# A change to a kernel

A Trainium2 kernel in Tile. Each change is traced through the code before it is run; then its result is given, and at the end why.

## The inputs

From the reference program:

~~~python
D_MODEL = 1024
BATCH = 1
SEQ = 1024
DEPTH = 2
GRID_W = 64
CTX_LEN = 256
N_ATT_HEADS = 4
ATT_HEAD_DIM = 64
ATT_V_DIM = 2 * ATT_HEAD_DIM
QK_WIDTH = N_ATT_HEADS * 2 * ATT_HEAD_DIM
ATT_WIDTH = N_ATT_HEADS * ATT_V_DIM
CONV_WIDTH = D_MODEL // 4
CONV_WIDTH_K = 3
FOURIER_WIDTH = D_MODEL // 4
FOURIER_GROUPS = 4
FOURIER_GROUP_DIM = FOURIER_WIDTH // FOURIER_GROUPS
MIX_WIDTH = ATT_WIDTH + CONV_WIDTH + FOURIER_WIDTH
IN_WIDTH = 2 * QK_WIDTH + ATT_WIDTH + 3 * CONV_WIDTH + FOURIER_WIDTH
SPLITS = (QK_WIDTH, 2 * QK_WIDTH, 2 * QK_WIDTH + ATT_WIDTH,
          2 * QK_WIDTH + ATT_WIDTH + CONV_WIDTH,
          2 * QK_WIDTH + ATT_WIDTH + 2 * CONV_WIDTH,
          2 * QK_WIDTH + ATT_WIDTH + 3 * CONV_WIDTH)
D_FF = 4 * D_MODEL
Q_BLOCK = 128
ROPE_BASE = 10000.0
LN_EPS = 1e-5
RMS_EPS = 1e-5
DEEPNORM_ALPHA = (2 * DEPTH) ** 0.25
DEEPNORM_BETA = (8 * DEPTH) ** -0.25
kernel_name = "hymba_diffattn_conv_fnet_deepnorm_trunk"
def setup_inputs(seed: int = 0) -> dict:
    key = jax.random.key(seed)
    ks = jax.random.split(key, 20)
    f32 = jnp.float32
    D = D_MODEL
    x = jax.random.normal(ks[0], (BATCH, SEQ, D), f32)
    c = jax.random.normal(ks[1], (BATCH, D), f32)
    ctx = jax.random.normal(ks[2], (BATCH, CTX_LEN, D), f32)
    c_ctx = jax.random.normal(ks[3], (D,), f32)
    w_mod = jax.random.normal(ks[4], (DEPTH, D, 6 * D), f32) * D ** -0.5
    b_mod = jax.random.normal(ks[5], (DEPTH, 6 * D), f32) * 0.02
    col_scale = jnp.ones((IN_WIDTH,), f32).at[2 * QK_WIDTH:2 * QK_WIDTH + ATT_WIDTH].set(DEEPNORM_BETA)
    w_in = jax.random.normal(ks[6], (DEPTH, D, IN_WIDTH), f32) * D ** -0.5 * col_scale
    diff_lambda = jax.random.normal(ks[7], (DEPTH, 4, ATT_HEAD_DIM), f32) * 0.1
    subln_w = 1.0 + 0.02 * jax.random.normal(ks[8], (DEPTH, ATT_V_DIM), f32)
    conv_w = jax.random.normal(ks[9], (DEPTH, CONV_WIDTH_K, CONV_WIDTH), f32) * CONV_WIDTH_K ** -0.5
    conv_b = jax.random.normal(ks[10], (DEPTH, CONV_WIDTH), f32) * 0.02
    w_out = jax.random.normal(ks[11], (DEPTH, MIX_WIDTH, D), f32) * MIX_WIDTH ** -0.5 * DEEPNORM_BETA
    ln1_g = 1.0 + 0.02 * jax.random.normal(ks[12], (DEPTH, D), f32)
    ln1_b = 0.02 * jax.random.normal(ks[13], (DEPTH, D), f32)
    w_up = jax.random.normal(ks[14], (DEPTH, D, D_FF), f32) * D ** -0.5 * DEEPNORM_BETA
    w_down = jax.random.normal(ks[15], (DEPTH, D_FF, D), f32) * D_FF ** -0.5 * DEEPNORM_BETA
    ln2_g = 1.0 + 0.02 * jax.random.normal(ks[16], (DEPTH, D), f32)
    ln2_b = 0.02 * jax.random.normal(ks[17], (DEPTH, D), f32)
    return {"x": x, "c": c, "ctx": ctx, "c_ctx": c_ctx, "w_mod": w_mod, "b_mod": b_mod,
            "w_in": w_in, "diff_lambda": diff_lambda, "subln_w": subln_w, "conv_w": conv_w,
            "conv_b": conv_b, "w_out": w_out, "ln1_g": ln1_g, "ln1_b": ln1_b, "w_up": w_up,
            "w_down": w_down, "ln2_g": ln2_g, "ln2_b": ln2_b}
def setup_inputs(seed=0):
    import zlib
    import numpy as np
    out = dict(_drawn_inputs(seed))
    spreads = {}
    factors = {'b_mod': 2.808, 'diff_lambda': 3.539, 'subln_w': 8.0, 'conv_b': 8.0}
    for name, (base, spread) in spreads.items():
        noise = np.random.default_rng([zlib.crc32(name.encode()), seed]).standard_normal(out[name].shape)
        drawn = base * np.exp(spread * noise) if base else spread * noise
        out[name] = __import__('jax').numpy.asarray(drawn.astype(out[name].dtype))
    for name, factor in factors.items():
        out[name] = (out[name] * factor).astype(out[name].dtype)
    return out
~~~

## The kernel

This version passes the check below. Parts that the changes do not touch are left out, as marked.

~~~python
import math
import numpy as np
import concourse.bacc as bacc
import concourse.bass as bass
import concourse.tile as tile
from concourse import mybir
from concourse.bass_utils import run_bass_kernel_spmd
F32 = mybir.dt.float32
F32R = mybir.dt.float32r
AF = mybir.ActivationFunctionType
ALU = mybir.AluOpType
AX = mybir.AxisListType
PSUM = bass.MemoryType.PSUM
DRAM = bass.MemoryType.DRAM
D = 1024
SEQ = 1024
CTX = 256
TOK = SEQ + CTX
DEPTH = 2
NH = 4
FF = 4096
KT = D // 128
NFF = FF // 128
ALPHA = (2 * DEPTH) ** 0.25
SCALE = 64 ** -0.5
LN_EPS = 1e-5
RMS_EPS = 1e-5
Q0, K0, U0, GB0, GC0, FB0 = 0, 4, 8, 10, 12, 14
REST = [(0, 2), (0, 3), (0, 4), (0, 5), (1, 0), (1, 1), (1, 2), (1, 3), (1, 4), (1, 5)]
NREST0 = 6
WQ = 2
BG = 4
SQ = 'scalar'
def host_layout(a):
    a = {k: np.asarray(v) for k, v in a.items()}
    xa = np.concatenate([a["x"][0], a["ctx"][0]], axis=0)
    o = {}
    o["xn"] = xa
    o["xT"] = xa.T.reshape(KT, 128, TOK)
    o["cT"] = np.stack([a["c"][0], a["c_ctx"]], 0).reshape(2, KT, 128).transpose(2, 1, 0)
    wm = a["w_mod"]
    o["wm01"] = wm[0][:, :2048].reshape(KT, 128, 2, KT, 128).transpose(3, 1, 0, 2, 4)
    o["wmr"] = np.stack([wm[l][:, c * D:(c + 1) * D].reshape(KT, 128, D).transpose(1, 0, 2)
                         for l, c in REST])
    o["bmc"] = a["b_mod"].reshape(2, 6, KT, 128).transpose(3, 0, 1, 2)
    o["bmr"] = a["b_mod"].reshape(2, 6, D)
    wi = a["w_in"]
    cols = [0, 128, 256, 384, 512, 640, 768, 896, 1536, 1664, 1792, 1920, 2048, 2176, 2304, 2432]
    o["wi"] = np.stack([np.stack([wi[l][:, c:c + 128].reshape(KT, 128, 128).transpose(1, 0, 2)
                                  for c in cols]) for l in range(2)])
    o["wv"] = wi[:, :, 1024:1536].reshape(2, KT, 128, 2, 256).transpose(0, 3, 2, 1, 4)
    o["wo"] = a["w_out"].reshape(2, KT, 128, D)
    o["wu"] = a["w_up"].reshape(2, KT, 128, NFF, 128).transpose(0, 3, 2, 1, 4)
    o["wd"] = a["w_down"].reshape(2, NFF, 128, D)
    cw = np.concatenate([a["conv_w"], a["conv_b"][:, None]], axis=1)
    o["cw"] = cw.reshape(2, 4, 2, 128).transpose(3, 0, 2, 1)
    ln = np.stack([a["ln1_g"], a["ln1_b"], a["ln2_g"], a["ln2_b"]], 1)
    o["lnr"] = ln
    o["lnc"] = ln.reshape(2, 4, KT, 128).transpose(3, 0, 1, 2)
    o["sub"] = a["subln_w"].T
    o["dl"] = a["diff_lambda"].reshape(1, 512)
    return {k: np.ascontiguousarray(v) for k, v in o.items()}
def const_arrays():
    o = {}
# ... lines 65 to 70 left out
    d = p % 64
    ang = (pos[d // 32] * inv[d % 16][:, None]).astype(np.float32).astype(np.float64)
    o["rc"] = np.cos(ang)
    o["rs"] = np.sin(ang) * np.where(d % 32 < 16, -1.0, 1.0)[:, None]
    i = np.arange(64)
    th = 2 * np.pi * ((i[:, None] * i[None]) % 64) / 64
    c = np.kron(np.eye(2), np.cos(th))
    s = np.kron(np.eye(2), np.sin(th))
    o["dm"] = np.stack([np.concatenate([c, -s], 1), np.concatenate([s, c], 1),
                        np.concatenate([-s, -c], 1)], 1)
    tr = (8 * np.arange(128)[None, :] + np.arange(8)[:, None]).reshape(-1)
    ph = 2 * np.pi * ((p[:, None] * tr[None]) % 1024) / 1024
    tc = (2 * np.arange(128)[None, :] + np.arange(2)[:, None]).reshape(-1)
    pc = 2 * np.pi * ((p[:, None] * tc[None]) % 256) / 256
    o["dc"] = np.concatenate([np.cos(ph) / 256, np.cos(pc) / 128], 1)
    o["ds"] = np.concatenate([np.sin(ph) / 256, np.sin(pc) / 128], 1)
    o["id"] = np.eye(128)
    o["f4"] = np.array([[1, 0], [0, 1], [1, 0], [0, 1]])
    return {k: np.ascontiguousarray(v.astype(np.float32)) for k, v in o.items()}
def chunks(n):
    out = []
    c = 0
    while c < n:
        out.append((c, min(512, n - c)))
        c += 512
    return out
class Prog:
    def __init__(self, nc, tc, a, out, pools):
        self.nc, self.tc, self.a, self.out = nc, tc, a, out
        self.cp, self.sp, self.pp, self.dp = pools
        self.n = 0
        self.wsrc, self.wrdy = [], []
        self.WQ = 2
        self.sq = getattr(nc, SQ)
        self.bg = []
    def nm(self, s):
        self.n += 1
        return f"{s}_{self.n}"
    def s5(self, dt=F32, shape=(128, 1280)):
        return self.sp.tile(list(shape), dt, tag="s5", bufs=self.N5, name=self.nm("a"))
    def s4(self, dt=F32, shape=(128, 1024)):
        return self.sp.tile(list(shape), dt, tag="s4", bufs=self.N4, name=self.nm("b"))
    def sm(self, shape, dt=F32, bufs=4, tag=None):
        tag = tag or "sm" + "x".join(map(str, shape))
        return self.cp.tile(list(shape), dt, tag=tag, bufs=bufs, name=self.nm("c"))
    def cst(self, shape, dt=F32):
        n = self.nm("k")
        return self.cp.tile(list(shape), dt, tag=n, bufs=1, name=n)
    def p3(self):
        t = self.pp.tile([128, 3, 512], F32, tag="p3", bufs=2, name=self.nm("p"))
        return t.rearrange("p a b -> p (a b)")
    def p1(self):
        return self.pp.tile([128, 512], F32, tag="p1", bufs=2, name=self.nm("q"))
    def dr(self, shape, dt=F32):
        n = self.nm("d")
        return self.dp.tile(list(shape), dt, tag=n, bufs=1, name=n)
    def load(self, dst, src):
        if dst.dtype == F32R:
            dst = dst.bitcast(F32)
        self.nc.sync.dma_start(dst, src)
    def store(self, dst, src):
        if src.dtype == F32R:
            src = src.bitcast(F32)
        self.sq.dma_start(dst, src)
    def lo(self, out, x, hi, eng=None):
        (eng or self.nc.vector).tensor_tensor(out, x, hi, op=ALU.subtract)
    def mm3(self, out, lh, ll, rh, rl, start, stop):
        mm = self.nc.tensor.matmul
        mm(out, lh, rh, start=start, stop=False)
        mm(out, lh, rl, start=False, stop=False)
        mm(out, ll, rh, start=False, stop=stop)
    def wq_push(self, src, shape, los=None):
        self.wsrc.append((src, shape, los))
    def wq_fill(self, depth):
        while self.wsrc and len(self.wrdy) < depth:
            src, shape, los = self.wsrc.pop(0)
            self.wrdy.append(self.wblock(src, shape, los=los))
    def wget(self):
        self.wq_fill(1)
        return self.wrdy.pop(0)
    def run_bg(self, n):
        while n > 0 and self.bg:
            try:
                n -= next(self.bg[0])
            except StopIteration:
                self.bg.pop(0)
    def flush_bg(self):
        while self.bg:
            self.run_bg(1)
# ... lines 160 to 211 left out
        ps = self.p1()
        for kt in range(KT):
# ... lines 214 to 218 left out
        pt = self.p1()
# ... lines 220 to 225 left out
    def mod_rest(self, idx):
# ... lines 227 to 231 left out
        for kt in range(KT):
            w = self.sp.tile([128, 1024], F32, tag="mw", bufs=2, name=self.nm("w"))
# ... lines 234 to 244 left out
        for v in vecs:
            hi = self.s4(F32R)
            lo = self.s4(F32R)
            nc.scalar.copy(hi, acc[v])
            self.lo(lo, acc[v], hi)
            yield 1
            if ch in (2, 5):
                row = self.s4(F32, [1, 1024])
                br = self.s4(F32, [1, 1024])
                self.load(br, self.a["bmr"][l, ch:ch + 1])
                for n in range(2):
                    ps = self.p1()
                    sl = slice(512 * n, 512 * n + 512)
                    nc.tensor.matmul(ps, self.ones, hi[:, sl], start=True, stop=False)
                    nc.tensor.matmul(ps, self.ones, lo[:, sl], start=False, stop=True)
                    nc.vector.tensor_tensor(row[:, sl], ps[0:1], br[:, sl], op=ALU.add)
                g = self.dr([1, 1024])
                self.store(g, row)
                self.grow[(l, ch, v)] = g
            else:
                ps = self.p1()
                for ct in range(KT):
                    sl = slice(128 * ct, 128 * ct + 128)
                    o = ps[:, 2 * ct:2 * ct + 2]
                    nc.tensor.matmul(o, hi[:, sl], self.ones[:, 0:2], start=True, stop=False)
                    nc.tensor.matmul(o, lo[:, sl], self.ones[:, 0:2], start=False, stop=True)
                pv = ps[:, 0:16].rearrange("p (k two) -> p k two", two=2)[:, :, 0]
                if ch in (1, 4):
                    nc.vector.scalar_tensor_tensor(self.modc[:, l, ch, v], pv, 1.0, self.bmc[:, l, ch],
                                                   op0=ALU.add, op1=ALU.add)
                else:
                    nc.vector.tensor_tensor(self.modc[:, l, ch, v], pv, self.bmc[:, l, ch], op=ALU.add)
            yield 0
    def fold(self, l, which, lc, ch, vecs):
        nc = self.nc
        A = self.cst([128, 2, KT])
        B = self.cst([128, 2, KT])
        for v in vecs:
            nc.vector.tensor_tensor(A[:, v], self.lnc[:, lc, which], self.modc[:, l, ch + 1, v], op=ALU.mult)
            nc.vector.tensor_tensor(B[:, v], self.lnc[:, lc, which + 1], self.modc[:, l, ch + 1, v], op=ALU.mult)
            nc.vector.tensor_tensor(B[:, v], B[:, v], self.modc[:, l, ch, v], op=ALU.add)
        return A, B
    def first_xmod(self):
        nc = self.nc
        X = []
        self.wq_push(self.a["wi"][0, FB0], [128, KT, 128])
        self.wq_push(self.a["wi"][0, FB0 + 1], [128, KT, 128])
        W, ps = [], []
        def part(kt):
            for b in range(2):
                for c, w in chunks(TOK):
                    self.mm3(ps[b][:, c:c + w], W[b][0][:, kt], W[b][1][:, kt], X[kt][0][:, c:c + w],
                             X[kt][1][:, c:c + w], kt == 0, kt == KT - 1)
        for kt in range(KT):
            x = self.s5()
            self.mod_first(kt)
            self.load(x, self.a["xT"][kt])
            for v, sl in ((0, slice(0, SEQ)), (1, slice(SEQ, TOK))):
                nc.vector.tensor_scalar(x[:, sl], x[:, sl], self.modc[:, 0, 1, v, kt:kt + 1],
                                        self.modc[:, 0, 0, v, kt:kt + 1], op0=ALU.mult, op1=ALU.add)
            hi = self.s5(F32R)
            lo = self.s5(F32R)
            nc.scalar.copy(hi, x)
            self.lo(lo, x, hi, nc.gpsimd)
            X.append((hi, lo))
            if kt == 1:
                W = [self.wget(), self.wget()]
# ... lines 312 to 314 left out
        part(KT - 1)
        return X, ps
    def wblock(self, src, shape, eng=None, los=None):
        raw = self.s4(F32, shape)
        self.load(raw, src)
        hi = self.s4(F32R, shape)
        lo = (los or self.s4)(F32R, shape)
        self.nc.scalar.copy(hi, raw)
        self.lo(lo, raw, hi, eng)
        return hi, lo
    def proj(self, X, n, bg=0):
        wh, wl = self.wget()
        self.wq_fill(self.WQ)
        ps = self.p3()
        for c, w in chunks(n):
            if bg:
                self.run_bg(1)
            for kt in range(KT):
                xh, xl = X[kt]
                self.mm3(ps[:, c:c + w], wh[:, kt], wl[:, kt], xh[:, c:c + w], xl[:, c:c + w],
                         kt == 0, kt == KT - 1)
        return ps
    def qk(self, ps, n, h, key):
        nc = self.nc
        x = self.s5()
        if key == "q":
            nc.scalar.mul(x[:, :n], ps[:, :n], SCALE)
        else:
            nc.scalar.copy(x[:, :n], ps[:, :n])
        sh = self.s4()
        nc.vector.stream_shuffle(sh, x[:, :SEQ], [i ^ 16 for i in range(32)])
# ... lines 346 to 349 left out
        lo = self.s5(F32R)
        nc.scalar.copy(hi[:, :n], x[:, :n])
        self.lo(lo[:, :n], x[:, :n], hi[:, :n])
        dh = self.dr([128, TOK])
        dl = self.dr([128, TOK])
        self.store(dh[:, :n], hi[:, :n])
        self.store(dl[:, :n], lo[:, :n])
        self.qkd[(key, h)] = (dh, dl)
    def vproj(self, X, l, pair):
        nc = self.nc
        w = [self.wget(), self.wget()]
        self.wq_fill(self.WQ)
        for t in range(TOK // 128):
            ps = self.p1()
            sl = slice(128 * t, 128 * t + 128)
            for kt in range(KT):
                xh, xl = X[kt]
                wh, wl = w[kt // 4]
                self.mm3(ps[:, :256], xh[:, sl], xl[:, sl], wh[:, kt % 4], wl[:, kt % 4],
                         kt == 0, kt == KT - 1)
            if t % 2 == 0:
                v = self.s4(F32R, [128, 2, 2, 256])
            nc.scalar.copy(v[:, 0, t % 2], ps[:, :256])
            self.lo(v[:, 1, t % 2], ps[:, :256], v[:, 0, t % 2])
            if t % 2:
                for i in range(2):
                    self.store(self.Vd[pair][i][:, t - 1:t + 1], v[:, i])
            yield
    def mt_store(self, kt, hi, lo, n):
        g, i = self.MTG[kt]
        self.store(self.MT[g][0][i, :, :n], hi[:, :n])
        self.store(self.MT[g][1][i, :, :n], lo[:, :n])
    def mix_out(self, x, kt, n):
        hi = self.s5(F32R)
        lo = self.s5(F32R)
        self.nc.scalar.copy(hi[:, :n], x[:, :n])
        self.lo(lo[:, :n], x[:, :n], hi[:, :n])
        self.mt_store(kt, hi, lo, n)
    def conv_u(self, X, n):
        z = self.s5()
        ps = self.proj(X, n)
        self.nc.scalar.copy(z[:, :n], ps[:, :n])
        return z
    def conv_gc(self, X, l, b, n, z):
        nc = self.nc
        ps = self.proj(X, n)
        nc.vector.tensor_tensor(z[:, :n], ps[:, :n], z[:, :n], op=ALU.mult)
        y = self.s5()
        c = self.cw[:, l, b]
        nc.vector.tensor_scalar(y[:, :n], z[:, :n], c[:, 1:2], c[:, 3:4], op0=ALU.mult, op1=ALU.add)
        for s, e in ((0, SEQ), (SEQ, n)):
            if e > s:
                nc.vector.scalar_tensor_tensor(y[:, s + 1:e], z[:, s:e - 1], c[:, 0:1], y[:, s + 1:e],
                                               op0=ALU.mult, op1=ALU.add)
                nc.vector.scalar_tensor_tensor(y[:, s:e - 1], z[:, s + 1:e], c[:, 2:3], y[:, s:e - 1],
                                               op0=ALU.mult, op1=ALU.add)
        return y
    def conv_gb(self, X, b, n, y):
        ps = self.proj(X, n)
        self.nc.vector.tensor_tensor(y[:, :n], ps[:, :n], y[:, :n], op=ALU.mult)
        self.mix_out(y, 4 + b, n)
    def fourier1(self, PS, n):
# ... lines 412 to 414 left out
        for b in range(2):
            f = self.s5()
            nc.scalar.copy(f[:, :n], PS[b][:, :n])
            eo = self.s4(F32, [128, 2, 4, 128])
            e, o = eo[:, 0], eo[:, 1]
            fv = f.rearrange("p (a q) -> p a q", q=128)
            R = self.s5(F32, [128, 10, 128])
# ... lines 422 to 441 left out
            lo = self.s5(F32R, [128, 10, 128])
            nc.scalar.copy(hi[:, :nr], R[:, :nr])
            self.lo(lo[:, :nr], R[:, :nr], hi[:, :nr])
            comps.append((hi, lo))
    def fourier2(self, n):
        nc = self.nc
        nr = n // 128
        comps = self.comps
        raw = self.s4(F32, [128, 3, 256])
        self.load(raw, self.a["dm"])
        dm = self.s4(F32R, [128, 3, 256]), self.s4(F32R, [128, 3, 256])
        nc.scalar.copy(dm[0], raw)
        self.lo(dm[1], raw, dm[0])
        cs = []
        for k in ("dc", "ds"):
            r = self.s5()
            self.load(r[:, :n], self.a[k][:, :n])
            h, lw = self.s5(F32R), self.s5(F32R)
            nc.scalar.copy(h[:, :n], r[:, :n])
            self.lo(lw[:, :n], r[:, :n], h[:, :n])
            cs.append((h, lw))
        terms = {0: [(0, 0)], 4: [(1, 0)],
                 1: [(2, 0), (5, 2)], 7: [(2, 0), (5, 1)],
# ... lines 465 to 467 left out
        for b in range(2):
            hi, lo = comps[b]
            po = self.p3()
            for r0 in range(0, nr, 2):
                ps = self.p1()
                for i in range(2):
                    tl = terms[r0 + i]
                    for j, (comp, m) in enumerate(tl):
                        self.mm3(ps[:, 256 * i:256 * i + 256], hi[:, comp], lo[:, comp],
                                 dm[0][:, m], dm[1][:, m], j == 0, j == len(tl) - 1)
                pm = self.s4(F32R, [128, 2, 512])
                nc.scalar.copy(pm[:, 0], ps)
                self.lo(pm[:, 1], ps, pm[:, 0])
                for i in range(2):
                    sl = slice(128 * (r0 + i), 128 * (r0 + i) + 128)
                    for j in range(2):
                        c = slice(256 * i + 128 * j, 256 * i + 128 * j + 128)
                        self.mm3(po[:, sl], pm[:, 0, c], pm[:, 1, c], cs[j][0][:, sl], cs[j][1][:, sl],
                                 j == 0, j == 1)
            h, lw = self.s5(F32R), self.s5(F32R)
            for s, e, nn in ((0, SEQ, 8), (SEQ, n, 2)):
                if e > s:
                    pv = po[:, s:e].rearrange("p (r s) -> p r s", r=nn)
                    hv = h[:, s:e].rearrange("p (s r) -> p r s", r=nn)
                    lv = lw[:, s:e].rearrange("p (s r) -> p r s", r=nn)
                    nc.scalar.copy(hv, pv)
                    self.lo(lv, pv, hv)
            self.mt_store(6 + b, h, lw, n)
    def in_proj(self, X, l, PS=None):
        n = TOK if l == 0 else SEQ
        self.WQ = WQ
        self.qkd = {}
        self.Vd = [[self.dr([128, 10, 256]) for _ in range(2)] for _ in range(2)]
        self.MTG = {4: (0, 0), 5: (0, 1), 6: (0, 2), 7: (0, 3), 0: (1, 0), 1: (1, 1), 2: (1, 2), 3: (2, 0)}
        self.MT = [[self.dr([c, 128, TOK]) for _ in range(2)] for c in (4, 3, 1)]
        wi = self.a["wi"][l]
        self.bg = [self.mod_rest(i) for i in (range(NREST0) if l == 0 else range(NREST0, len(REST)))]
        units = ["f0", "f1", "k0", "q0", "v0", "u0", "c0", "g0", "k1", "q1", "u1", "c1", "g1",
                 "k2", "q2", "k3", "q3", "v1"]
        base = {"f": FB0, "k": K0, "q": Q0, "u": U0, "c": GC0, "g": GB0}
        if PS is not None:
            units = units[2:]
        for u in units:
            b = int(u[1])
            if u[0] == "v":
                for i in range(2):
                    self.wq_push(self.a["wv"][l, b, :, 4 * i:4 * i + 4], [128, 4, 256])
            else:
                self.wq_push(wi[base[u[0]] + b], [128, KT, 128])
        self.wq_fill(2)
        if PS is None:
            PS = []
        else:
            self.fourier1(PS, n)
        st = {}
        for u in units:
            b = int(u[1])
            if u[0] == "f":
                PS.append(self.proj(X, n))
                if b:
                    self.fourier1(PS, n)
            elif u[0] in "kq":
                if u == "k0":
                    self.rc = self.s4()
                    self.load(self.rc, self.a["rc"])
                    self.rs = self.s4()
                    self.load(self.rs, self.a["rs"])
                m = TOK if u[0] == "k" else n
                self.qk(self.proj(X, m), m, b, u[0])
            elif u == "v0":
                for _ in self.vproj(X, l, 0):
                    pass
                self.fourier2(n)
            elif u[0] == "u":
                st["z"] = self.conv_u(X, n)
            elif u[0] == "c":
                st["y"] = self.conv_gc(X, l, b, n, st["z"])
            elif u[0] == "g":
                self.conv_gb(X, b, n, st["y"])
            self.run_bg(BG if u != "v0" else 2 * BG)
        self.flush_bg()
        self.v1 = self.vproj(X, l, 1)
    def v_load(self, h):
        V = []
        for i in range(2):
            v = self.s5(F32R, [128, 10, 128])
            self.load(v, self.Vd[h // 2][i][:, :, 128 * (h % 2):128 * (h % 2) + 128])
            V.append(v)
        return V
    def head_load(self, h, l):
        n = TOK if l == 0 else SEQ
        qh, ql = self.qkd[("q", h)]
        kh, kl = self.qkd[("k", h)]
        Q, K = [], []
        for p in range(2):
            r = slice(64 * p, 64 * p + 64)
            q = self.s5(F32R)
            self.load(q[0:64, :n], qh[r, :n])
            self.load(q[64:128, :n], ql[r, :n])
            k = self.s5(F32R), self.s5(F32R)
            for i in range(2):
                self.load(k[0][64 * i:64 * i + 64], kh[r])
                self.load(k[1][64 * i:64 * i + 64], kl[r])
            Q.append(q)
            K.append(k)
        return Q, K
    def att_S(self, l, h, qb, keys, p, E, S, sums):
        nc = self.nc
        Q, K = self.heads[h]
        nk = len(keys)
        k0 = 128 * keys[0]
        nkey = 128 * nk
        qs = slice(128 * qb, 128 * qb + 128)
        ps = self.p3()
        for c, w in chunks(nkey):
            ks = slice(k0 + c, k0 + c + w)
            nc.tensor.matmul(ps[:, c:c + w], Q[p][:, qs], K[p][0][:, ks], start=True, stop=False)
            nc.tensor.matmul(ps[:, c:c + w], Q[p][:, qs], K[p][1][:, ks], start=False, stop=True)
        mx = self.sm([128, 1], bufs=16)
        nc.vector.reduce_max(mx, ps[:, :nkey], axis=AX.X, negate=True)
        e = self.s5()
        s = sums[:, qb:qb + 1] if p == 0 else self.sm([128, 1], bufs=16)
        nc.scalar.activation(e[:, :nkey], ps[:, :nkey], AF.Exp, bias=mx, accum_out=s)
        E.append(e)
        S.append(s)
    def att_mix(self, l, nkey, E, S):
        nc = self.nc
        cf = self.sm([128, 1], bufs=16)
        nc.vector.reciprocal(cf, S[1])
        nc.vector.scalar_tensor_tensor(cf, cf, self.nlam[:, l:l + 1], S[0], op0=ALU.mult, op1=ALU.mult)
        nc.gpsimd.tensor_scalar(E[1][:, :nkey], E[1][:, :nkey], cf, 0.0, op0=ALU.mult, op1=ALU.add)
        nc.gpsimd.tensor_tensor(E[0][:, :nkey], E[1][:, :nkey], E[0][:, :nkey], op=ALU.add)
    def att_T(self, nk, E, aT, b):
        nc = self.nc
        for g in range((nk + 3) // 4):
            w = min(4, nk - 4 * g)
            pt = self.p1().rearrange("p (a q) -> p a q", q=128)
            for i in range(w):
                c = 128 * (4 * g + i)
                nc.tensor.transpose(pt[:, i], E[0][:, c:c + 128], self.ident)
            ah, al = aT[g]
            bs = slice(128 * b, 128 * b + 128)
            nc.scalar.copy(ah[:, :w, bs], pt[:, :w])
            self.lo(al[:, :w, bs], pt[:, :w], ah[:, :w, bs])
    def att_AV(self, l, h, qb, keys, aT, oT, sums, m):
        nc = self.nc
        V = self.vh[h]
        nk = len(keys)
        po = self.p1()[:, :256]
        for i, kt in enumerate(keys):
            ah, al = aT[i // 4]
            self.mm3(po, V[0][:, kt], V[1][:, kt], ah[:, i % 4], al[:, i % 4], i == 0, i == nk - 1)
        o = oT[:, 128 * qb:128 * qb + 256]
        nc.scalar.copy(o, po)
        sq = self.s4(F32, [128, 256])
        nc.scalar.activation(sq, po, AF.Square)
        ms = m[:, qb:qb + 2]
        nc.vector.scalar_tensor_tensor(ms, sums[:, qb:qb + 2], RMS_EPS, sums[:, qb:qb + 2],
                                       op0=ALU.mult, op1=ALU.mult)
        yield
        ps = self.p1()
        for t in range(2):
            c = slice(128 * t, 128 * t + 128)
            nc.tensor.matmul(ps[:, 2 * t:2 * t + 2], sq[:, c], self.one, start=True, stop=True)
        pv = ps[:, 0:4].rearrange("p (t two) -> p t two", two=2)[:, :, 0]
        nc.vector.scalar_tensor_tensor(ms, pv, 1.0 / 128, ms, op0=ALU.mult, op1=ALU.add)
        if h == NH - 1:
            nc.gpsimd.tensor_tensor(ms, ms, self.mhalf[:, 0:2], op=ALU.pow)
    def att_fin(self, l, h, oT, m):
        nc = self.nc
        n = TOK if l == 0 else SEQ
        nb = n // 128
        nc.gpsimd.tensor_tensor(m[:, :nb], m[:, :nb], self.mhalf[:, :nb], op=ALU.pow)
        yield
        pt = self.p1()
        nc.tensor.transpose(pt[0:nb, 0:128], m[:, :nb], self.ident)
        mr = self.sm([10, 128], bufs=2)
        nc.vector.tensor_copy(mr[0:nb], pt[0:nb, 0:128])
        dm = self.dr([10, 128])
        self.store(dm[0:nb], mr[0:nb])
        mb = self.s5()
        self.load(mb[:, :n], dm.rearrange("a b -> (a b)")[None, :n].to_broadcast([128, n]))
        nc.vector.scalar_tensor_tensor(oT[:, :n], oT[:, :n], self.sub[:, l:l + 1], mb[:, :n],
                                       op0=ALU.mult, op1=ALU.mult)
        self.mix_out(oT, h, n)
    def att_last(self, l, oT, m):
        nc = self.nc
        n = TOK if l == 0 else SEQ
        hi, lo = self.last
        for c, w in chunks(n):
            pt = self.p1()
            for i in range(w // 128):
                t = c // 128 + i
                nc.tensor.transpose(pt[:, 128 * i:128 * i + 128], m[:, t:t + 1].to_broadcast([128, 128]),
                                    self.ident)
            cs = slice(c, c + w)
            nc.vector.scalar_tensor_tensor(oT[:, cs], oT[:, cs], self.sub[:, l:l + 1], pt[:, :w],
                                           op0=ALU.mult, op1=ALU.mult)
            nc.scalar.copy(hi[:, cs], oT[:, cs])
            self.lo(lo[:, cs], oT[:, cs], hi[:, cs])
            yield
    def attention(self, l):
        jobs = []
        for h in range(NH):
            groups = [(2 * j, range(0, 10)) for j in range(4)]
            if l == 0:
                groups.insert(3, (8, range(8, 10)))
            for gi, (qb, keys) in enumerate(groups):
                for b in range(2):
                    jobs.append((h, qb, keys, b, gi == 0 and b == 0, gi == len(groups) - 1 and b == 1))
        st = {}
        tails = []
        for kt in range(KT):
            self.wq_push(self.a["wo"][l, kt], [128, D], self.s5)
        self.heads = {0: self.head_load(0, l)}
        self.vh = {}
        def run_tails():
            for f in list(tails):
                try:
                    next(f)
                except StopIteration:
                    tails.remove(f)
        def v1(k):
            for _ in range(k):
                try:
                    next(self.v1)
                except StopIteration:
                    pass
        N = len(jobs)
        for i in range(N + 3):
            if i < N:
                h, qb, keys, b, first, last = jobs[i]
                if first:
                    st["h", h] = (self.s5(), self.sm([128, 10], bufs=3, tag="sums"),
                                  self.sm([128, 10], bufs=3, tag="mrow"))
                st[i] = E, S = [], []
                self.att_S(l, h, qb + b, keys, 0, E, S, st["h", h][1])
            if i < 2:
                v1(5)
                if i == 1:
                    v1(1)
                    self.vh[0] = self.v_load(0)
            if 0 < i <= N:
                self.att_mix(l, 128 * len(jobs[i - 1][2]), *st[i - 1])
            if i < N:
                self.att_S(l, h, qb + b, keys, 1, E, S, st["h", h][1])
                if qb == 2 and b == 1 and h + 1 < NH:
                    self.heads[h + 1] = self.head_load(h + 1, l)
                    self.vh[h + 1] = self.v_load(h + 1)
                if h == NH - 1 and qb == 4:
                    self.wq_fill(4 if b == 0 else 8)
            run_tails()
            k = i - 2
            if 0 <= k < N:
                h, qb, keys, b, first, last = jobs[k]
                nk = len(keys)
                if b == 0:
                    st["aT", h, qb] = [(self.s4(F32R, [128, 4, 256]), self.s4(F32R, [128, 4, 256]))
                                       for _ in range((nk + 3) // 4)]
                self.att_T(nk, st.pop(k)[0], st["aT", h, qb], b)
            k = i - 3
            if 0 <= k < N:
                h, qb, keys, b, first, last = jobs[k]
                if b == 1:
                    tails.append(self.att_AV(l, h, qb, keys, st.pop(("aT", h, qb)), *st["h", h]))
                    next(tails[-1])
                if h and qb == 0 and b == 1:
                    tails.append(self.att_fin(l, h - 1, st["h", h - 1][0], st["h", h - 1][2]))
                    next(tails[-1])
        self.wq_fill(8)
        self.tails = tails
        oT, _, m = st["h", NH - 1]
        self.last = self.s5(F32R), self.s5(F32R)
        self.fin = self.att_last(l, oT, m)
    def layernorm(self, y):
        nc = self.nc
        st = self.sm([128, 2, 6], bufs=3)
        for i in range(2):
            nc.vector.bn_stats(st[:, i], y[:, 512 * i:512 * i + 512])
        mv = self.sm([128, 2], bufs=4, tag="mv")
        nc.vector.bn_aggr(mv, st)
        r = self.sm([128, 1], bufs=16)
        nc.vector.tensor_scalar(r, mv[:, 1:2], LN_EPS, None, op0=ALU.add)
        nc.gpsimd.tensor_tensor(r, r, self.mhalf[:, 0:1], op=ALU.pow)
        nc.vector.tensor_scalar(y, y, mv[:, 0:1], r, op0=ALU.subtract, op1=ALU.mult)
    def bcast(self, ap):
        t = self.s4()
        self.load(t, ap.to_broadcast([128, D]))
        return t
    def to_T(self, ys, A, B, v, X, t0):
        nc = self.nc
        w = 128 * len(ys)
        for kp in range(KT // 2):
            pt = self.p1()
            tmp = self.s4(F32, [128, 512])
            for k in range(2):
                kt = 2 * kp + k
                for i, y in enumerate(ys):
                    nc.tensor.transpose(pt[:, w * k + 128 * i:w * k + 128 * i + 128],
                                        y[:, 128 * kt:128 * kt + 128], self.ident)
            for k in range(2):
                kt = 2 * kp + k
                hi, lo = X[kt]
                sl = slice(t0, t0 + w)
                pk = pt[:, w * k:w * k + w]
                tk = tmp[:, w * k:w * k + w]
                nc.scalar.activation(hi[:, sl], pk, AF.Identity, bias=B[:, v, kt:kt + 1],
                                     scale=A[:, v, kt:kt + 1])
                if k:
                    nc.vector.tensor_scalar(tk, pk, A[:, v, kt:kt + 1], B[:, v, kt:kt + 1],
                                            op0=ALU.mult, op1=ALU.add)
                else:
                    nc.scalar.activation(tk, pk, AF.Identity, bias=B[:, v, kt:kt + 1],
                                         scale=A[:, v, kt:kt + 1])
                self.lo(lo[:, sl], tk, hi[:, sl], nc.gpsimd)
            yield
    def out_proj(self, l):
        nc = self.nc
        n = TOK if l == 0 else SEQ
        T = n // 128
        W = [self.wget() for kt in range(KT)]
        A, B = self.fold(l, 0, l, 3, (0, 1) if l == 0 else (0,))
# ... lines 790 to 796 left out
        def step(k=1):
            for _ in range(k):
                if work:
                    try:
                        next(work[0])
                    except StopIteration:
                        work.pop(0)
                        step()
        def mload(t):
            sl = slice(128 * t, 128 * t + 128)
            ld[t] = (self.s4(F32R, [128, KT, 128]), self.s4(F32R, [128, KT, 128]), self.p3())
            for g, k0, k1 in ((0, 4, 8), (1, 0, 3)):
                for i in range(2):
                    self.load(ld[t][i][:, k0:k1], self.MT[g][i][:, :, sl].rearrange("k p t -> p k t"))
        order = (4, 5, 6, 7, 0, 1, 2, 3)
        def mms(t, c, part=3):
            mh, ml, ps = ld[t]
            sl = slice(128 * t, 128 * t + 128)
            for i, kt in enumerate(order):
                if (i < 7 and part & 1) or (i == 7 and part & 2):
                    lh, ll = (mh[:, kt], ml[:, kt]) if i < 7 else (self.last[0][:, sl], self.last[1][:, sl])
                    self.mm3(ps[:, c:c + 512], lh, ll, W[kt][0][:, c:c + 512],
                             W[kt][1][:, c:c + 512], i == 0, i == KT - 1)
        def post(t):
            ps = ld.pop(t)[2]
            v = int(t >= 8)
            if v not in gs:
                gs[v] = self.bcast(self.grow[(l, 2, v)])
            xr = self.s4()
            self.load(xr, self.xres[t])
            y = self.s4()
            nc.vector.tensor_tensor(y, ps[:, :D], gs[v], op=ALU.mult)
# ... lines 829 to 831 left out
            nc.gpsimd.tensor_tensor(xr, xr, lb, op=ALU.add)
            d = self.dr([128, D])
            self.store(d, xr)
            self.X2d[t] = d
            return y
        ys = {}
        mload(0)
        mload(1)
        mms(0, 0, 1)
        for f in self.tails:
            for _ in f:
                pass
        mms(0, 512, 1)
        next(self.fin)
        mms(1, 0, 1)
        for _ in self.fin:
            pass
        mms(1, 512, 1)
        for t in range(T):
            if t >= 2:
                mload(t)
            for c in (0, 512):
                mms(t, c, 2 if t < 2 else 3)
                step()
            ys[t] = post(t)
            if t == 1:
                X2 += [(self.s5(F32R), self.s5(F32R)) for _ in range(KT)]
            if t % 2 == 0 and t >= 2:
                work.append(self.to_T([ys.pop(t - 2), ys.pop(t - 1)], A, B, int(t - 2 >= 8), X2, 128 * (t - 2)))
        work.append(self.to_T([ys.pop(T - 2), ys.pop(T - 1)], A, B, int(T - 2 >= 8), X2, 128 * (T - 2)))
# ... lines 862 to 864 left out
    def up(self, X2, l, f, n):
        nc = self.nc
        ps = self.proj(X2, n)
        r = self.s5()
        nc.scalar.activation(r[:, :n], ps[:, :n], AF.Relu)
        hi, lo = self.s5(F32R), self.s5(F32R)
        nc.scalar.activation(hi[:, :n], r[:, :n], AF.Square)
        nc.gpsimd.tensor_tensor(r[:, :n], r[:, :n], r[:, :n], op=ALU.mult)
        self.lo(lo[:, :n], r[:, :n], hi[:, :n])
        return hi, lo
    def down(self, l, j, H, n, post=None, W=None, step=None):
        nc = self.nc
        if W is None:
            W = {0: [self.wget() for i in range(2)]}
# ... lines 879 to 899 left out
    def mlp(self, X2, l):
# ... lines 901 to 904 left out
        H = {}
        seq = [("u", 0), ("u", 1), ("u", 2)]
        J = NFF // 2
# ... lines 908 to 918 left out
        def fold_res(t):
            v = int(t >= 8)
            if v not in self.gs:
                self.gs[v] = self.bcast(self.grow[(l, 5, v)])
            xr = self.s4()
            self.load(xr, self.X2d[t])
            y = self.acc[t]
            nc.gpsimd.tensor_tensor(y, y, self.gs[v], op=ALU.mult)
            nc.vector.scalar_tensor_tensor(y, xr, ALPHA, y, op0=ALU.mult, op1=ALU.add)
# ... lines 928 to 933 left out
    def finish(self, l):
        nc = self.nc
        n = TOK if l == 0 else SEQ
        T = n // 128
        last = l == DEPTH - 1
        W = {}
# ... lines 940 to 952 left out
        X = []
        if not last:
            A, B = self.fold(l + 1, 2, l, 0, (0, 1))
# ... lines 956 to 958 left out
        def step(k=1):
            for _ in range(k):
                if work:
                    try:
                        next(work[0])
                    except StopIteration:
                        work.pop(0)
                        step()
        def resid(t, eng):
            y = ys[t]
            v = int(t >= 8)
            if last or v == 0:
# ... lines 971 to 975 left out
                else:
                    d = self.dr([128, D])
                    self.store(d, xr)
                    xres[t] = d
        def pair(t):
            if not X:
                X.extend((self.s5(F32R), self.s5(F32R)) for _ in range(KT))
            yield from self.to_T([ys[t], ys[t + 1]], A, B, int(t >= 8), X, 128 * t)
            for i in range(2):
                resid(t + i, nc.gpsimd)
                ys.pop(t + i)
            yield
        def post(t):
            y = self.acc[t]
            self.layernorm(y)
            ys[t] = y
            if last:
                resid(t, nc.vector if t == T - 1 else nc.gpsimd)
            elif t % 2:
                work.append(pair(t - 1))
# ... lines 996 to 1000 left out
def build(nc, a, out, upto=99):
    Prog.N5, Prog.N4 = 25, 20
    with tile.TileContext(nc, schedule_with_timeline_sim=True) as tc:
        with tc.tile_pool(name="cp", bufs=1) as cp, tc.tile_pool(name="sp", bufs=1) as sp, \
             tc.tile_pool(name="pp", bufs=1, space=PSUM) as pp, \
             tc.tile_pool(name="dp", bufs=1, space=DRAM) as dp:
            P = Prog(nc, tc, a, out, (cp, sp, pp, dp))
            P.setup()
            P.lam()
            P.xres = {t: a["xn"][128 * t:128 * t + 128] for t in range(10)}
            X, PS = P.first_xmod()
            step = 0
            for l in range(DEPTH):
                for f in (lambda: P.in_proj(X, l, PS if l == 0 else None), lambda: P.attention(l), lambda: P.out_proj(l),
                          lambda: P.mlp(X2, l), lambda: P.finish(l)):
                    if step >= upto:
                        return P
                    r = f()
                    if step % 5 == 2:
                        X2 = r
                    if step % 5 == 4:
                        X = r
                    step += 1
    return P
def kernel(**inputs):
    arr = host_layout(inputs)
    arr.update(const_arrays())
    nc = bacc.Bacc("TRN2", target_bir_lowering=False, num_devices=1, dynamic_dma_scratch_size=1024)
    a = {k: nc.dram_tensor(k, list(v.shape), F32, kind="ExternalInput").ap() for k, v in arr.items()}
    out = nc.dram_tensor("out", [SEQ, D], F32, kind="ExternalOutput").ap()
    build(nc, a, out)
    r = run_bass_kernel_spmd(nc, [arr], core_ids=[0])
    return np.asarray(r.results[0]["out"]).reshape(1, SEQ, D)
~~~

## The check

Each version is built for the chip and then run in the instruction-level simulator with its race detector on. The run must end, and the outputs must be finite and agree with the reference within bounds. A version can fail by a data race, a semaphore race, a deadlock, NaN or inf, wrong values, a read of memory that it has not written, or a refusal by the build. The simulator fills memory that was never written with NaN and refuses most reads of bytes that still belong to an earlier tile. Tile gives a tile its slot at its first write; tiles of one tag take their slots in the order in which the code first writes them, while other ready work may be reordered; a deadlock over slots is found when the kernel is built.

## Change 1, to the kernel above

~~~diff
--- before.py
+++ after.py
@@ -30,6 +30,8 @@
 NREST0 = 6
 WQ = 2
 BG = 4
+SLICES = (2, 4, 7)
+LAG = 2
 SQ = 'scalar'
 def host_layout(a):
     a = {k: np.asarray(v) for k, v in a.items()}
@@ -368,12 +370,12 @@
                 self.mm3(ps[:, :256], xh[:, sl], xl[:, sl], wh[:, kt % 4], wl[:, kt % 4],
                          kt == 0, kt == KT - 1)
             if t % 2 == 0:
-                v = self.s4(F32R, [128, 2, 2, 256])
-            nc.scalar.copy(v[:, 0, t % 2], ps[:, :256])
-            self.lo(v[:, 1, t % 2], ps[:, :256], v[:, 0, t % 2])
+                v = self.s4(F32, [128, 2, 256])
             if t % 2:
-                for i in range(2):
-                    self.store(self.Vd[pair][i][:, t - 1:t + 1], v[:, i])
+                nc.vector.tensor_copy(v[:, 1], ps[:, :256])
+                self.store(self.Vd[pair][:, t - 1:t + 1], v)
+            else:
+                nc.scalar.copy(v[:, 0], ps[:, :256])
             yield
     def mt_store(self, kt, hi, lo, n):
         g, i = self.MTG[kt]
@@ -497,7 +499,7 @@
         n = TOK if l == 0 else SEQ
         self.WQ = WQ
         self.qkd = {}
-        self.Vd = [[self.dr([128, 10, 256]) for _ in range(2)] for _ in range(2)]
+        self.Vd = [self.dr([128, 10, 256]) for _ in range(2)]
         self.MTG = {4: (0, 0), 5: (0, 1), 6: (0, 2), 7: (0, 3), 0: (1, 0), 1: (1, 1), 2: (1, 2), 3: (2, 0)}
         self.MT = [[self.dr([c, 128, TOK]) for _ in range(2)] for c in (4, 3, 1)]
         wi = self.a["wi"][l]
@@ -548,12 +550,9 @@
         self.flush_bg()
         self.v1 = self.vproj(X, l, 1)
     def v_load(self, h):
-        V = []
-        for i in range(2):
-            v = self.s5(F32R, [128, 10, 128])
-            self.load(v, self.Vd[h // 2][i][:, :, 128 * (h % 2):128 * (h % 2) + 128])
-            V.append(v)
-        return V
+        v = self.s5(F32, [128, 10, 128])
+        self.load(v, self.Vd[h // 2][:, :, 128 * (h % 2):128 * (h % 2) + 128])
+        return v
     def head_load(self, h, l):
         n = TOK if l == 0 else SEQ
         qh, ql = self.qkd[("q", h)]
@@ -605,18 +604,21 @@
             for i in range(w):
                 c = 128 * (4 * g + i)
                 nc.tensor.transpose(pt[:, i], E[0][:, c:c + 128], self.ident)
-            ah, al = aT[g]
             bs = slice(128 * b, 128 * b + 128)
-            nc.scalar.copy(ah[:, :w, bs], pt[:, :w])
-            self.lo(al[:, :w, bs], pt[:, :w], ah[:, :w, bs])
+            if g == 1:
+                nc.vector.tensor_copy(aT[g][:, :w, bs], pt[:, :w])
+            else:
+                nc.scalar.copy(aT[g][:, :w, bs], pt[:, :w])
+            yield
     def att_AV(self, l, h, qb, keys, aT, oT, sums, m):
         nc = self.nc
         V = self.vh[h]
         nk = len(keys)
         po = self.p1()[:, :256]
         for i, kt in enumerate(keys):
-            ah, al = aT[i // 4]
-            self.mm3(po, V[0][:, kt], V[1][:, kt], ah[:, i % 4], al[:, i % 4], i == 0, i == nk - 1)
+            nc.tensor.matmul(po, V[:, kt], aT[i // 4][:, i % 4], start=i == 0, stop=i == nk - 1)
+            if i in SLICES and i < nk - 1:
+                yield
         o = oT[:, 128 * qb:128 * qb + 256]
         nc.scalar.copy(o, po)
         sq = self.s4(F32, [128, 256])
@@ -694,7 +696,15 @@
                 except StopIteration:
                     pass
         N = len(jobs)
-        for i in range(N + 3):
+        none = iter(())
+        avq = []
+        def av():
+            if avq:
+                try:
+                    next(avq[0])
+                except StopIteration:
+                    avq.pop(0)
+        for i in range(N + LAG + 1):
             if i < N:
                 h, qb, keys, b, first, last = jobs[i]
                 if first:
@@ -707,6 +717,7 @@
                 if i == 1:
                     v1(1)
                     self.vh[0] = self.v_load(0)
+            av()
             if 0 < i <= N:
                 self.att_mix(l, 128 * len(jobs[i - 1][2]), *st[i - 1])
             if i < N:
@@ -716,24 +727,30 @@
                     self.vh[h + 1] = self.v_load(h + 1)
                 if h == NH - 1 and qb == 4:
                     self.wq_fill(4 if b == 0 else 8)
-            run_tails()
-            k = i - 2
+            k = i - LAG
+            T = none
             if 0 <= k < N:
                 h, qb, keys, b, first, last = jobs[k]
                 nk = len(keys)
                 if b == 0:
-                    st["aT", h, qb] = [(self.s4(F32R, [128, 4, 256]), self.s4(F32R, [128, 4, 256]))
-                                       for _ in range((nk + 3) // 4)]
-                self.att_T(nk, st.pop(k)[0], st["aT", h, qb], b)
-            k = i - 3
-            if 0 <= k < N:
-                h, qb, keys, b, first, last = jobs[k]
-                if b == 1:
-                    tails.append(self.att_AV(l, h, qb, keys, st.pop(("aT", h, qb)), *st["h", h]))
-                    next(tails[-1])
-                if h and qb == 0 and b == 1:
-                    tails.append(self.att_fin(l, h - 1, st["h", h - 1][0], st["h", h - 1][2]))
-                    next(tails[-1])
+                    st["aT", h, qb] = [self.s4(F32, [128, 4, 256]) for _ in range((nk + 3) // 4)]
+                T = self.att_T(nk, st.pop(k)[0], st["aT", h, qb], b)
+            next(T, None)
+            av()
+            for _ in T:
+                pass
+            run_tails()
+            if 0 <= k < N and b == 1:
+                def whole(l=l, h=h, qb=qb, keys=keys, fin=(h and qb == 0)):
+                    g = self.att_AV(l, h, qb, keys, st.pop(("aT", h, qb)), *st["h", h])
+                    yield from g
+                    if fin:
+                        f = self.att_fin(l, h - 1, st["h", h - 1][0], st["h", h - 1][2])
+                        next(f)
+                        tails.append(f)
+                avq.append(whole())
+        while avq:
+            av()
         self.wq_fill(8)
         self.tails = tails
         oT, _, m = st["h", NH - 1]
~~~

### Trace

1. The hunks, in order.
 - Constants `SLICES = (2, 4, 7)` and `LAG = 2` are new.
 - `vproj`: one F32 s4 tile `[128, 2, 256]` replaces the hi/lo tile, and there is one store per two tokens blocks.
 - `in_proj`: `self.Vd` is now one DRAM tile per pair.
 - `v_load`: one F32 s5 tile per head instead of two.
 - `att_T`: a generator that writes one F32 s4 tile per g. g = 1 is copied on VectorE, the others on ScalarE.
 - `att_AV`: one F32 matmul per key block, with a yield after i = 2, 4, 7.
 - `attention`: queue `avq`, with `av()` called twice per trip. `run_tails` moves, `att_fin` is appended from inside `whole`, and `while avq: av()` follows the loop.

2. Is the V path whole? For t even, `nc.scalar.copy(v[:, 0], ps[:, :256])`. For t odd, `nc.vector.tensor_copy(v[:, 1], ...)`, then the store to `[:, t - 1:t + 1]`. With t = 0,1; 4,5; 8,9 all ten blocks are written. `v1(5)`, `v1(5)`, `v1(1)` run all ten before `self.vh[0] = self.v_load(0)`. Pair 0 was stored in `in_proj`. Both halves of v are written before the store, so the V path closes.

3. Are the operands legal? `nc.tensor.matmul(po, V[:, kt], aT[i // 4][:, i % 4], ...)` takes F32 from SBUF on both sides, with output 256 columns wide in one bank. F32 matmul already appears with `sq` and `self.one`. VectorE copies PSUM to SBUF at four bytes. The Trainium skill allows VectorE to read PSUM. aT for nk = 10 is 4 + 4 + 2 blocks: `w = min(4, nk - 4 * g)` writes exactly those that `i // 4, i % 4` reads. Nothing unwritten is read here.

4. Does splitting the accumulation over yields damage it? po is a whole p1 tile, that is one bank. Transposes between the slices go to the other p1 slot, another bank. The Trainium skill's PSUM page confines the bit clearing of a first matmul to its own bank, so the open sum in po survives.

5. How many `av()` calls does one `whole` take? With nk = 10: call 1 does i = 0..2, call 2 i = 3,4, call 3 i = 5..7. Call 4 does i = 8,9, the copy to `o`, `sq` and `ms`, and stops at the bare `yield`. Call 5 writes `ps = self.p1()` from `sq`, and `fin` if set, then ends. So five calls. Two jobs make one whole, and two trips give four calls: the queue falls behind by one call per group. With nk = 2 a whole takes two calls.

6. Trips by hand, layer 1. N = 32, 4 groups a head, groups g = 0..15. Group g is pushed at the end of trip 2g + 3. Numbering calls from c = 0 at trip 4, call c falls in trip 4 + c//2, and whole g takes calls 5g..5g+4.
 - Whole 0: calls 0-4, trips 4-6.
 - Whole 10: calls 50-54, trips 29-31.
 - Whole 11: calls 55-59, trips 31-33. `sq` comes in call 58 (trip 33) and `ps` in call 59.
 - Whole 12 starts at call 60, trip 34, the last trip.

7. What does the backlog hold? Each unfinished group keeps three s4 tiles. Group g's tiles are first written in trip 2g + 2 (k = 2g): group 14 in trip 30, group 15 in trip 32. The other long-lived s4 tiles come from `wq_fill(4 if b == 0 else 8)` at h = 3, qb = 4, trips 28 and 29. `wblock` takes `hi = self.s4(F32R, shape)` and `lo` from `self.s5`. The eight `wo` blocks thus hold eight s4 slots until `out_proj` uses them. The wv blocks were taken by `vproj` at trip 0, so all eight ready blocks are wo. N4 is 20.

8. Do trips 30 and 31 get through? Live are 8 hi and groups 10..13 (12 tiles), 20 in all. Group 14 needs a slot. po of whole 10 is already placed, and its remaining matmuls need only V and aT, so they can run and free three slots. `aT14[0]`, `sq` of whole 10 and `aT14[1]` take them. The last, `aT14[2]`, waits for that `sq` to go. `ps` of whole 10 follows pt of g = 2 in tag p1 and finds the other bank free, since po is read out. So `sq` frees its slot. This stretch closes, with s4 full again: 8 + groups 11..14.

9. Does trip 32 get through? po of whole 11 sits in one p1 slot. The three tiles of group 15 need slots. The remaining matmuls of whole 11 depend on no new tile, so they can run ahead and free the tiles of group 11. Group 15 takes all three. s4 is then 8 hi + groups 12, 13, 14, 15 = 8 + 12 = 20, full.

10. Trip 33, call 58: `sq = self.s4(F32, [128, 256])` for whole 11 is the next s4 tile, number 21. Who could free a slot? The hi tiles are read only in `out_proj`'s `mms`, whose first p3 product also feeds later work. Its p1 and s4 tiles come later still, and most of W's last reads need `ld` tiles of tag s4 queued behind `sq`. Groups 12..15 are read only by the matmuls of wholes 12..15, into their own po tiles of tag p1. po of whole 12 is first written in call 60. Before it in tag p1 stands `ps` of whole 11 (call 59), whose first write is `nc.tensor.matmul(ps[:, 2 * t:...], sq[:, c], self.one, ...)`, which needs `sq`. Hence `sq` waits for an aT slot, aT waits for po 12, po 12 waits its turn behind ps 11, and ps 11 waits for `sq`. A free bank does not help, because first writes of one tag keep the code's order. Reordering of ready work does not break this cycle.

11. Was this absent before? Formerly a group's AV ran in the trip after its last transpose, so at most two groups were alive and `sq` never met four waiting groups. The lag is what this change adds. In layer 0 a head takes 22 calls against 20 given. The queue falls behind only 8 in all, so fewer groups are waiting there.

12. Remaining place: when is head 2's result stored in layer 1? Its `att_fin` is appended at call 64, inside `while avq`, after the last `run_tails`. `out_proj` runs `mload(0)` and `mload(1)`, which read `MT[1]` rows 0..2, before `for f in self.tails`. Row 2 is head 2 (`2: (1, 2)`), not yet stored in that fresh DRAM tile. That is a second fault, a read of unwritten DRAM. In layer 0 the same append falls at call 70, trip 39 of 42, and `run_tails` finishes it in time.

13. Left out in part: `out_proj`, `mlp`, `finish` and others. The cycle in step 10 rests on printed lines only.

14. Weighing: the DRAM read would show only in the simulator, in layer 1's `out_proj`. The slot cycle on s4 and p1 in layer 1's attention is found while the build assigns slots, and holds on every schedule. The forecast is a deadlock at build.

Verdict before the run: it deadlocks (chance of passing: 3 in 100).

### Result

The version deadlocked.

~~~text
DeadlockException: Deadlock detected!
Tile b_2774_16507 (needed by I-16508, InstActivation from kernel.py::625) is waiting for a slot of tag 's4' of pool 'sp' (bufs=20); all of that tag's slots are held by b_2265_14438, b_2268_14444, b_2669_16137, b_2670_16138, b_2671_16139, b_2703_16260, b_2706_16266, b_2708_16270, b_2709_16271, b_2710_16272, b_2725_16327, b_2728_16333, b_2731_16339, b_2734_16345, b_2747_16398, b_2748_16399, b_2749_16400, b_2768_16482, b_2769_16483, b_2770_16484.
If the tiles on a line above must be live at the same time, raise bufs= for their tag or give some of them another tag.
  line 1048, in kernel: build(nc, a, out)
  line 1020, in build: with tile.TileContext(nc, schedule_with_timeline_sim=True) as tc:
~~~

## Trying a fix

Steps 5 and 10 found this: `sq` `b_2774_16507` waits while all 20 `s4` slots hold eight `wo` blocks and four `aT` triples. A repair must finish each whole within its four calls; two cuts in `SLICES` supply that, and cure step 12's late store too.

~~~diff
--- before.py
+++ after.py
@@ -31,5 +31,5 @@
 WQ = 2
 BG = 4
-SLICES = (2, 4, 7)
+SLICES = (3, 6)
 LAG = 2
 SQ = 'scalar'
~~~

A ten-block whole now takes four calls, so group g, pushed in trip 2g + 3, ends in trip 2g + 5. At most two groups, 6 `aT` tiles, stand beside 8 `hi`, one `sq` and one `raw`: 16 of 20. In layer 1, head 2's `att_fin` is appended in trip 29 and finished by `run_tails`. In the middle of a head, tag `s5` reaches about 24 of 25. Left-out lines remain a small risk. Chance of passing: 90 in 100.

The patched version passed the check.

The pass bears out the cause and cures the fault for the check; the chip was not tried. It gives up one stop: slices of 4, 3 and 3 key blocks replace 3, 2, 3 and 2. "A repair must finish each whole within its four calls" is too strong: a third `av()` per trip, untested, would also match demand. Step 12's late store was never run alone.

## Why change 1 failed

The deciding rule is the check's: tiles of one tag are first written in the order of the code, so a free p1 bank cannot let a later product pass `ps`. Before the change one `next` issued all of a group's products, in the trip after its last transpose, and `run_tails` finished it a trip later. No backlog of waiting groups could build up.

On a chip. The build stops while the instructions are being ordered, so no program exists and nothing reaches a chip.

The trace in hindsight. The forecast was right, and so was the cause. Step 10 decided it, on the counts of steps 5 to 9; the listed holders fit four waiting groups and eight `hi` blocks. One false step, 7: "The other long-lived s4 tiles come from `wq_fill(4 if b == 0 else 8)`". Six of the eight do; b_2265 and b_2268 come from `self.wq_fill(self.WQ)` at the start of `vproj` in trip 0. The total of eight stands. Step 2 lists only three of the five pairs of blocks; 2,3 and 6,7 are written in the same way, so its conclusion holds. The second fault, step 12, was not run, since the build stopped first. The patched version lacks it: `att_fin` of head 2 is appended in trip 29 and finished by `run_tails` in that trip. No deciding line was left out.

To carry over. When work is cut into slices pulled from a queue, count the pulls one item needs against the pulls given per item, the final one included. Then multiply the largest backlog by the tiles each item holds, add prefetched blocks of the same tag and the tile about to be written, and compare with bufs. Where the sum is larger, ask whether a holder can be freed without that tile: in steps 8 and 9 one can, in step 10 none can.
